# A change to a kernel

A Trainium2 kernel in raw Bass. Each change is traced through the code before it is run; then its result is given, and at the end why.

## The inputs

From the reference program:

~~~python
D_MODEL = 1024
BATCH = 1
SEQ = 512
DEPTH = 2
GRID_W = 64
CTX_LEN = 256
N_EVEN = (DEPTH + 1) // 2
N_ODD = DEPTH // 2
EPS = 1e-6
ML_HEADS = 4
ML_DK = 64
ML_DV = 128
ML_CHUNK = 64
SC_WIDTH = D_MODEL // 2
CONV_K = 3
HYB_SIZES = (ML_HEADS * ML_DK, ML_HEADS * ML_DK, ML_HEADS * ML_DV, ML_HEADS * ML_DV, 4 * ML_HEADS, SC_WIDTH, SC_WIDTH, SC_WIDTH)
HYB_IN = sum(HYB_SIZES)
HYB_OUT = ML_HEADS * ML_DV + SC_WIDTH
ATT_HEADS = 16
KV_HEADS = 4
HEAD_DIM = 64
ATT_IN = (ATT_HEADS + 2 * KV_HEADS) * HEAD_DIM
Q_BLOCK = 128
ROPE_THETA = 10000.0
MLP_HIDDEN = 4 * D_MODEL
MEM_LEN = 256
ROPE_THETA_2 = 500000.0
MLA_HEADS = 8
MLA_NOPE = 64
MLA_ROPE = 32
MLA_V = 64
MLA_Q_LORA = 384
MLA_KV_LORA = 256
DIFF_HEADS = 8
DIFF_D = 64
DIFF_ROT = DIFF_D // 4
MEM_HEADS = 4
MEM_HD = 128
N_BRANCH = 3
D_FF = 4 * D_MODEL
DEEPNORM_ALPHA = (2 * DEPTH) ** 0.25
DEEPNORM_BETA = (8 * DEPTH) ** -0.25
LN_EPS = 1e-5
MLA_OUT = MLA_HEADS * MLA_V
DIFF_QK = DIFF_HEADS * 2 * DIFF_D
def setup_inputs(seed=0):
    out = dict(first_inputs(seed))
    for name, value in second_inputs(seed + 1).items():
        if name != "x":
            out[name + "_2"] = value
    return out
def setup_inputs(seed=0):
    import zlib
    import numpy as np
    out = dict(_drawn_inputs(seed))
    spreads = {}
    factors = {'mlstm_norm_g': 5.931,
     'q_norm_g': 8.0,
     'k_norm_g': 8.0,
     'b_gate_2': 8.0,
     'mla_q_norm_2': 8.0,
     'mla_kv_norm_2': 8.0,
     'mla_w_uq_2': 3.527,
     'diff_lambda_2': 5.394,
     'diff_subln_2': 8.0}
    for name, (base, spread) in spreads.items():
        noise = np.random.default_rng([zlib.crc32(name.encode()), seed]).standard_normal(out[name].shape)
        drawn = base * np.exp(spread * noise) if base else spread * noise
        out[name] = __import__('jax').numpy.asarray(drawn.astype(out[name].dtype))
    for name, factor in factors.items():
        out[name] = (out[name] * factor).astype(out[name].dtype)
    return out
~~~

## The kernel

This version passes the check below. Parts that the changes do not touch are left out, as marked.

~~~python
from contextlib import ExitStack, contextmanager
import concourse.bass as bass
from concourse import mybir
F32, F32R, I32 = mybir.dt.float32, mybir.dt.float32r, mybir.dt.int32
ACT, ALU, AXX, AXXY = mybir.ActivationFunctionType, mybir.AluOpType, mybir.AxisListType.X, mybir.AxisListType.XY
P = 128
D, KT = 1024, 8
CTX, SEQ = 256, 512
TOK = CTX + SEQ
HALF = TOK // 2
X0 = CTX
EPS, LN_EPS = 1e-6, 1e-5
# ... lines 13 to 20 left out
QUARTERS = 4
# ... lines 22 to 26 left out
class Count:
    def __init__(self, credit=0):
        self.base, self.k = credit, 0
    def next(self, n=1):
        self.k += n
        return self.base + self.k
# ... lines 33 to 37 left out
        self.scored, self.exps_done, self.maxima_ready, self.combined = Count(), Count(), Count(), Count()
        self.high_done, self.low_ready, self.raw_done, self.turned_ready = Count(), Count(), Count(), Count()
        self.operands_ready, self.values_ready = Count(), Count()
        self.output_done, self.roots_done, self.diag_ready, self.scaled = Count(), Count(), Count(), Count()
class Tiles:
    def __init__(self, done, entered, free=None):
        self.done, self.entered, self.free = done, entered, free
# ... lines 45 to 49 left out
    def take(self, pe):
        b, uses = self.reserve()
        pe.wait_ge(self.free[b], uses)
        return b
    def look(self, eng):
        b = self.at % 4
        self.at += 1
        eng.wait_ge(self.done, self.count.next())
        return b
    def skip(self, n=1):
        self.at += n
        self.count.next(n)
@contextmanager
def repeat(eng, trips, tiles, n_tiles, counts=(), chain=None):
# ... lines 64 to 72 left out
    tiles.at = 0
# ... lines 74 to 85 left out
    tiles.at = 0
    for (c, s), (b, k) in zip(pairs, starts):
        c.base, c.k = b, k + trips * s
def build(nc, a, out, n_blocks, extra):
    with ExitStack() as ctx:
        def sb(name, shape, dt=F32):
            return ctx.enter_context(nc.sbuf_tensor(name, shape, dt))
        def sem(name):
            return ctx.enter_context(nc.semaphore(name))
        psum = ctx.enter_context(nc.psum_tensor("psum", [P, 8, 512], F32))
        X = sb("X", [P, KT, TOK])
        Hh, Hl = sb("Hh", [P, KT, TOK], F32R), sb("Hl", [P, KT, TOK], F32R)
        Gh, Gl = sb("Gh", [P, KT, TOK], F32R), sb("Gl", [P, KT, TOK], F32R)
        raw = sb("raw", [P, 2, WORDS])
        Wh, Wl = sb("Wh", [P, 2, WORDS], F32R), sb("Wl", [P, 2, WORDS], F32R)
        M = sb("M", [P, 4096])
# ... lines 102 to 107 left out
        S0, S1 = sb("S0", [P, 512]), sb("S1", [P, 512])
        tab = sb("tab", [P, 4 * SEQ])
        const = sb("const", [P, CONST_COLS])
        ident, ones, bones, rot0, rot1, rot2 = (const[:, i * P:(i + 1) * P] for i in range(6))
# ... lines 112 to 121 left out
        soft = sb("soft", [P, 12])
# ... lines 123 to 126 left out
        w_landed = [sem("w_landed0"), sem("w_landed1")]
        w_high, w_low = sem("w_high"), sem("w_low")
        tile_done = sem("tile_done")
        bank_free = [sem(f"bank_free{b}") for b in range(4)]
        acc_done, acc_free = sem("acc_done"), sem("acc_free")
        handed, hand_free = sem("handed"), sem("hand_free")
        v_chain, a_chain = sem("v_chain"), sem("a_chain")
        for_pe, for_act = sem("for_pe"), sem("for_act")
        consts_loaded = sem("consts_loaded")
        loaded, layer_loaded, stored = sem("loaded"), sem("layer_loaded"), sem("stored")
        masks_loaded = sem("masks_loaded")
        ada_landed = [sem(f"ada_landed{s}") for s in range(4)]
        stage_landed = [sem(f"stage_landed{s}") for s in range(ADA_SLOTS)]
        ada_used, ada_summed = sem("ada_used"), sem("ada_summed")
        x_final, loops_entered = sem("x_final"), sem("loops_entered")
        layer_used, rows_done, sines = sem("layer_used"), sem("rows_done"), sem("sines")
        scored, exps_done, maxima_ready, combined = sem("scored"), sem("exps_done"), sem("maxima_ready"), sem("combined")
        high_done, low_ready, raw_done, turned_ready = sem("high_done"), sem("low_ready"), sem("raw_done"), sem("turned_ready")
# ... lines 145 to 150 stand in the diff
        head_values_high, head_values_ready = sem("head_values_high"), sem("head_values_ready")
        head_high, head_summed = sem("head_high"), sem("head_summed")
        block = ctx.enter_context(nc.Block())
        ada_read = []
        started_at = {"first": [], "latent": []}
        names = dict(locals())
        pe_program(nc, block, names, n_blocks)
        @block.sync
        def _(sp):
            sp.dma_start(vec[:], a["vec"]).then_inc(consts_loaded, 16)
            sp.dma_start(const[:], a["const"]).then_inc(consts_loaded, 16)
            for n in range(ADA_FIRST):
                if n == 4:
                    for dst, src in ((X[:, :, 0:CTX], a["ctxT"].rearrange("(k p) t -> p k t", p=P)),
                                     (X[:, :, X0:TOK], a["xT"].rearrange("(k p) t -> p k t", p=P))):
# ... lines 166 to 190 left out
            for k in range(KT):
                sp.wait_ge(x_final, 3 * KT + k + 1)
                sp.dma_start(out[k * P:(k + 1) * P, :], X[:, k, X0:TOK]).then_inc(stored, 16)
# ... lines 194 to 197 left out
def pool_program(nc, block, v, n_blocks):
    raw, Wh, Wl, stage, soft = (v[n] for n in ("raw", "Wh", "Wl", "stage", "soft"))
    @block.gpsimd
    def _(pool):
        converted, shares = [0], Count()
# ... lines 203 to 207 left out
        def low_blocks(until):
            while converted[0] < until:
                n = converted[0]
                if n % 2 == 0 and until - n >= 4:
                    with pool.Fori(n // 2, until // 2) as i:
                        for s in range(2):
                            low_block(2 * i + s, s)
                    converted[0] = until // 2 * 2
                else:
# ... lines 217 to 229 stand in the diff
            s, j = n % 16 % 3, n % 2
            for c in range(2):
                e = stage[:, s, c * SEQ:(c + 1) * SEQ]
                pool.tensor_scalar(e, e, soft[:, 4 * j + 2 + c:4 * j + 3 + c], None, ALU.mult).then_inc(v["combined"], 1)
        low_blocks(n_blocks)
VEC, LVEC = {}, {}
# ... lines 236 to 247 left out
        lo, hi = max(t0, p0), min(t0 + n, p0 + pn)
# ... lines 249 to 260 left out
def hybrid_scratch(v):
    M = v["M"]
    return [M[:, i * TOK:(i + 1) * TOK] for i in (1, 2, 3)] + [M[:, 3328:4096]]
def gate_rows(v, d):
    M = v["M"]
# ... lines 266 to 272 left out
def latent_scratch(v):
    M = v["M"]
    kv, kv_sq, q_sq = ([M[:, t * SEQ:(t + 1) * SEQ] for t in ts] for ts in ((0, 1), (2, 3), (4, 5, 6)))
    return kv, kv_sq, q_sq, M[:, 7 * SEQ:8 * SEQ], v["sc"][:, 48:52], v["sc"][:, 52:56]
def layer_norm_scratch(v):
    M, sc = v["M"], v["sc"]
    scaled = [M[:, i * SEQ:(i + 1) * SEQ] for i in range(KT)]
# ... lines 280 to 282 left out
def norm_scratch(v, at):
    M = v["M"]
# ... lines 285 to 293 left out
def act_program(nc, block, v, n_blocks, extra):
    X, M, hand, raw, Wh, psum, vec, lvec, sc, tab = (v[n] for n in ("X", "M", "hand", "raw", "Wh", "psum", "vec", "lvec", "sc", "tab"))
    S0, S1, D32 = v["S0"], v["S1"], v["D32"]
    handed, hand_free, a_chain, for_act = v["handed"], v["hand_free"], v["a_chain"], v["for_act"]
    @block.scalar
    def _(act):
        tiles = Tiles(v["tile_done"], v["loops_entered"])
# ... lines 301 to 303 left out
        def next_weights():
# ... lines 305 to 307 left out
            act.activation(Wh[:, s], raw[:, s], ACT.Copy).then_inc(v["w_high"], 1)
# ... lines 309 to 328 left out
        def head_begun():
            nonlocal point
            for j, (t0, n) in enumerate(ALL_SEGS):
                b = tiles.look(act)
                act.activation(v["Gh"][0:64, 7, t0:t0 + n], psum[0:64, b, 0:n], ACT.Copy, scale=0.125).then_inc(v["head_high"], 1)
                act.activation(v["Kh"][0:64, t0:t0 + n], psum[64:128, b, 0:n], ACT.Copy).then_inc(v["head_high"], 1)
# ... lines 335 to 369 left out
        def shifted_layer_norm(bcol, residual, followed=True):
# ... lines 371 to 374 left out
            for k in range(KT):
                act.wait_ge(for_act, wants.next())
                bias = v["lvec"][:, bcol + k:bcol + k + 1]
# ... lines 378 to 388 left out
        def shifted_rms(segs, layer, which, at=1024):
# ... lines 390 to 397 left out
            scaled = norm_scratch(v, at)
# ... lines 399 to 454 left out
        for tt in range(6):
# ... lines 456 to 479 left out
        for h in range(ML_HEADS):
# ... lines 481 to 486 left out
            for group, n in ((0, CTX), (1, SEQ)):
                tiles.skip(2)
                for step, (kt, dirs) in enumerate(ML_KEYS[group]):
                    act.wait_ge(for_act, wants.next())
                    for d in dirs:
                        lo, hi, dg = ml_range(group, kt, d)
                        S, j = (S0, 0) if d == "f" else (S1, 1)
                        bias = dict(bias=v["acol"][:, j, kt, h:h + 1])
# ... lines 495 to 528 left out
        diff_counts = DiffCounts()
# ... lines 530 to 546 left out
        act.sem_inc(v["exps_done"], 2)
# ... lines 548 to 552 left out
def second_act(act, v, tiles, used, used_centred, give, from_bank, loop, l, mlp, shifted_layer_norm, wants,
               next_weights, diff_counts):
    lvec, sc, psum = v["lvec"], v["sc"], v["psum"]
    def gate_from(b, i, m):
        at = LVEC["b_gate"] + i * KT + m
        from_bank(b, SEQ, ACT.Sigmoid, bias=lvec[:, at:at + 1])
    def gate(i, m):
        gate_from(used(), i, m)
    def high_sums(ms):
        act.wait_ge(v["for_act"], wants.next())
        for m in ms:
            act.activation(v["Gh"][:, m, X0:TOK], v["M"][:, m * SEQ:(m + 1) * SEQ], ACT.Copy).then_inc(v["high_done"], 1)
# ... lines 565 to 576 left out
    kv, kv_sq, q_sq, _, _, _ = latent_scratch(v)
    act.wait_ge(v["layer_loaded"], 64 + 16 * l)
    def latent_queries(t):
# ... lines 580 to 582 left out
        act.activation(q_sq[t], psum[:, b, :], ACT.Square).then_inc(v["handed"], 1)
# ... lines 584 to 590 left out
    from_bank(tiles.look(act), 4, ACT.Sqrt, scale=1.0 / 256, bias=sc[:, 60:61])
# ... lines 592 to 600 left out
    diff_act(act, v, tiles, next_weights, gate_from, diff_counts)
    branch(1, False, True)
    memory_act(act, v, tiles, next_weights, gate, diff_counts)
# ... lines 604 to 611 left out
def attention_views(v):
    flat = v["stage"].rearrange("p s c -> p (s c)")
    exps = [flat[:, 1536 * s:1536 * (s + 1)] for s in range(2)]
    k32, k2 = v["tab"][:, 0:TOK], v["tab"][:, TOK:2 * TOK]
    M = v["M"]
    q_raw, q_sq = ([M[:, (t + j) * SEQ:(t + j + 1) * SEQ] for j in range(2)] for t in (2, 4))
# ... lines 618 to 624 stand in the diff
def attention_act(act, v, tiles, next_weights, counts):
# ... lines 626 to 638 stand in the diff
            act.activation(key_rows(Gh, Ph, i, u % 4), psum[:, b, :].rearrange("p (k q) -> p k q", q=P),
# ... lines 640 to 649 stand in the diff
            c = slice(j * HALF, (j + 1) * HALF)
            act.activation(k32[:, c], psum[:, b, 0:HALF], ACT.Copy)
            act.activation(k2[:, c], psum[:, b, 0:HALF], ACT.Square).then_inc(v["raw_done"], 1)
        next_weights()
    def queries(t):
        b = tiles.look(act)
        act.activation(q_raw[t], psum[:, b, :], ACT.Copy, scale=vec[:, VEC["qg"]:VEC["qg"] + 1])
        act.activation(q_sq[t], psum[:, b, :], ACT.Square).then_inc(v["raw_done"], 1)
        next_weights()
    def values():
        for j in range(2):
            b = tiles.look(act)
            act.activation(v_raw[:, j * HALF:(j + 1) * HALF], psum[:, b, 0:HALF], ACT.Copy).then_inc(v["raw_done"], 1)
        next_weights()
    def root(n):
        b = tiles.look(act)
        act.activation(roots[:, 0:n], psum[:, b, 0:n], ACT.Sqrt, scale=1.0 / 64, bias=v["sc"][:, 60:61]).then_inc(v["roots_done"], 1)
    def high_keys():
        act.activation(Kh[:], k32, ACT.Copy).then_inc(v["high_done"], 1)
    def high_queries(t):
        act.activation(Qh[:], q_raw[t], ACT.Copy).then_inc(v["high_done"], 1)
    def high_values():
        for c, n in ((0, 4), (4, 2)):
            b = tiles.look(act)
            act.activation(Vh[:, c:c + n, :], psum[:, b, 0:n * P].rearrange("p (k d) -> p k d", d=P), ACT.Copy).then_inc(v["high_done"], 1)
# ... lines 675 to 726 left out
def latent_act(act, v, tiles, from_bank, next_weights, gate_from, gate, counts):
    psum, X, stage, soft, S0 = (v[n] for n in ("psum", "X", "stage", "soft", "S0"))
    root_q = latent_scratch(v)[4]
    Hh, Gh, Kh, Qh, Vh = (v[n] for n in ("Hh", "Gh", "Kh", "Qh", "Vh"))
    def exps(n):
# ... lines 732 to 736 left out
        last.then_inc(v["exps_done"], 1)
    def raw_queries():
        b = tiles.look(act)
        act.activation(S0[0:96, :], psum[0:96, b, :], ACT.Copy, scale=96 ** -0.5).then_inc(v["raw_done"], 1)
    def keys_and_raw_values(head):
        b = tiles.look(act)
        r = 4 + 2 * (head % 2)
        act.activation(Kh[0:64, 0:SEQ], psum[0:64, b, :], ACT.Copy).then_inc(v["high_done"], 1)
        act.activation(X[:, r:r + 2, 0:CTX], psum[:, b, :].rearrange("p (a t) -> p a t", t=CTX), ACT.Copy).then_inc(v["raw_done"], 1)
    def high_queries():
        act.wait_ge(v["turned_ready"], counts.turned_ready.next())
        act.activation(Qh[0:96, :], S0[0:96, :], ACT.Copy).then_inc(v["high_done"], 1)
    def high_values():
        b = tiles.look(act)
        act.activation(Vh[:, 0:4, :], psum[:, b, :].rearrange("p (a d) -> p a d", d=P), ACT.Copy).then_inc(v["high_done"], 1)
    def high_weights(qt):
        b = tiles.look(act)
        act.activation(Hh[:, qt // 2:KT:2, qt % 2 * P:(qt % 2 + 1) * P], psum[:, b, :].rearrange("p (a q) -> p a q", q=P),
                       ACT.Copy).then_inc(v["high_done"], 1)
    def high_output(head):
        b = tiles.look(act)
        rows = slice(64 * (head % 2), 64 * (head % 2) + 64)
        act.activation(Gh[rows, head // 2, X0:TOK], psum[64:128, b, :], ACT.Copy).then_inc(v["high_done"], 1)
# ... lines 760 to 764 left out
    def high_twin(c):
        act.wait_ge(v["turned_ready"], counts.turned_ready.next())
        act.activation((Qh[:], Kh[:, 0:SEQ])[c].rearrange("p (a t) -> p a t", t=CTX), X[:, 2 * c:2 * c + 2, 0:CTX],
                       ACT.Copy).then_inc(v["high_done"], 1)
    take_twin(0, 64 ** -0.5)
    raw_queries()
    from_bank(tiles.look(act), 4, ACT.Sqrt, scale=1.0 / 384, bias=v["sc"][:, 60:61])
# ... lines 772 to 777 left out
        more, before = h < 7, h > 0
# ... lines 779 to 803 left out
def diff_act(act, v, tiles, next_weights, gate_from, counts):
    psum, X, stage, soft, S0, S1 = (v[n] for n in ("psum", "X", "stage", "soft", "S0", "S1"))
    Hh, Gh, Kh, Qh, Vh = (v[n] for n in ("Hh", "Gh", "Kh", "Qh", "Vh"))
    def halves(x):
        return x.rearrange("p (a t) -> p a t", t=CTX)
    def exps(n):
        s, j = n % 3, n % 2
        act.wait_ge(v["maxima_ready"], counts.maxima_ready.next())
        for c in range(2):
            last = act.activation(stage[:, s, c * SEQ:(c + 1) * SEQ], psum[:, 4 + 2 * j + c, :], ACT.Exp,
                                  bias=soft[:, 4 * j + c:4 * j + c + 1], accum_out=soft[:, 4 * j + 2 + c:4 * j + 3 + c])
# ... lines 815 to 835 left out
    def output():
        b = tiles.look(act)
        act.activation(S0[:], psum[:, b, :], ACT.Copy)
        act.activation(S1[:], psum[:, b, :], ACT.Square).then_inc(v["output_done"], 1)
# ... lines 840 to 846 left out
        more, before = h < 7, h > 0
# ... lines 848 to 890 left out
def memory_act(act, v, tiles, next_weights, gate, counts):
    psum, X, stage, soft, sc = (v[n] for n in ("psum", "X", "stage", "soft", "sc"))
    Hh, Gh, Kh, Qh, Vh = (v[n] for n in ("Hh", "Gh", "Kh", "Qh", "Vh"))
    def exps(h):
        for i in range(2):
            act.wait_ge(v["maxima_ready"], counts.maxima_ready.next())
            for a in range(2):
                c, q = 4 * (h % 2) + 2 * i + a, 2 * i + a
                last = act.activation(stage[:, h % 3, q * CTX:(q + 1) * CTX], psum[:, 4 + 2 * (h % 2) + i, a * CTX:(a + 1) * CTX], ACT.Exp,
                                      bias=soft[:, c:c + 1], accum_out=sc[:, 20 + c:21 + c])
        last.then_inc(v["exps_done"], 1)
    def high(dst, src):
        act.activation(dst, src, ACT.Copy).then_inc(v["high_done"], 1)
# ... lines 904 to 941 left out
def pe_program(nc, block, v, n_blocks):
    Hh, Hl, Gh, Gl, Wh, Wl = (v[n] for n in ("Hh", "Hl", "Gh", "Gl", "Wh", "Wl"))
    Ph, Pl, Qh, Ql, Kh, Kl, Vh, Vl = (v[n] for n in ("Ph", "Pl", "Qh", "Ql", "Kh", "Kl", "Vh", "Vl"))
    psum, S0, S1, M, tab, diag, onesr = (v[n] for n in ("psum", "S0", "S1", "M", "tab", "diag", "onesr"))
    ones, bones, ident, rot0, rot1, rot2 = (v[n] for n in ("ones", "bones", "ident", "rot0", "rot1", "rot2"))
    @block.tensor
    def _(pe):
        tiles = Tiles(v["tile_done"], v["loops_entered"], v["bank_free"])
        n_block, low, ready, acc = [0], Count(2 * QUARTERS), Count(), Count()
        repeated = [0]
        def blocks_started():
            return n_block[0] + repeated[0]
# ... lines 954 to 983 left out
            mm.then_inc(v["tile_done"], 1)
        def project_block(act, segs, per_k=None, ks=range(KT)):
# ... lines 986 to 988 left out
        def project_first(*segs_of):
# ... lines 990 to 1000 left out
                            mm.then_inc(v["tile_done"], 1)
        def exact(dst_rows, n, lhsT, rhs):
            b = tiles.take(pe)
            pe.matmul(psum[0:dst_rows, b, 0:n], lhsT, rhs, start=True, stop=True).then_inc(v["tile_done"], 1)
# ... lines 1005 to 1022 left out
                column_sums(tiles.take(pe), 0, S0).then_inc(v["tile_done"], 1)
# ... lines 1024 to 1034 left out
            column_sums(b, 12, last_squares(v)).then_inc(v["tile_done"], 1)
# ... lines 1036 to 1050 left out
            mm.then_inc(v["tile_done"], 1)
# ... lines 1052 to 1065 left out
                        mm.then_inc(v["tile_done"], 1)
# ... lines 1067 to 1090 left out
        def ada_products(q):
            b = tiles.take(pe)
            for j in range(2):
# ... lines 1094 to 1103 left out
                for k in range(KT):
                    rows = slice(32 * (k % 4), 32 * (k % 4) + 32)
# ... lines 1106 to 1110 left out
                    mm.then_inc(v["tile_done"], 1)
# ... lines 1112 to 1118 left out
            mm.then_inc(v["tile_done"], 1)
# ... lines 1120 to 1142 left out
                    mm.then_inc(v["tile_done"], 1)
# ... lines 1144 to 1168 left out
        for h in range(ML_HEADS):
# ... lines 1170 to 1184 left out
                        head_spread(tiles.take(pe), j, v["tile_done"])
# ... lines 1186 to 1189 left out
                head_sums(tiles.take(pe), v["tile_done"])
# ... lines 1191 to 1197 left out
            for group, g0, n in ((0, 0, CTX), (1, X0, SEQ)):
# ... lines 1199 to 1203 left out
                def values(kt, d, count):
# ... lines 1205 to 1211 left out
                    c, first, last = slice(lo, hi), d not in started, count
# ... lines 1213 to 1223 left out
                            True, True).then_inc(v["tile_done"], 1)
# ... lines 1225 to 1241 left out
                mm.then_inc(v["tile_done"], 1)
# ... lines 1243 to 1254 left out
        for part in parts:
            output_part((3,), *part)
        ada(point)
        for m in range(2, KT):
            project_block(G, ALL_SEGS)
        rms_stats(ALL_SEGS)
# ... lines 1261 to 1267 stand in the diff
        rms_stats(X_SEGS)
        mlp(X_SEGS)
        for l in range(2):
            _, kv_sq, q_sq, kv_diag, _, _ = latent_scratch(v)
            def square_sums(squares):
                wait_ready()
                column_sums(tiles.take(pe), 0, squares).then_inc(v["tile_done"], 1)
            if l == 0:
                project_first(X_SEGS)
                project_block(H, X_SEGS)
            else:
                project_first(X_SEGS, X_SEGS)
            project_block(H, X_SEGS)
            square_sums(kv_sq[0])
            project_block(H, X_SEGS)
# ... lines 1283 to 1288 left out
            exact(P, 2, ones[0:64, :], v["sc"][0:64, 16:18])
            project_block(H, X_SEGS)
            project_block(H, X_SEGS)
            wait_ready()
            cq = [tuple(g[:, 4 + t, X0:TOK] for g in G) for t in range(3)]
            latent_pe(pe, v, tiles, weights, project_block, mm3, exact, cq, n_block, lambda: square_sums(q_sq[0]), diff_counts, blocks_started)
            tools = tiles, weights, project, project_block, wait_ready, mm3, psum, v["tile_done"]
            branch(pe, tools, H, G, True, lambda: None)
            last_spread = diff_pe(pe, v, tiles, weights, project_block, mm3, exact, diff_counts)
            branch(pe, tools, H, G, False, last_spread)
            memory_pe(pe, v, tiles, project_block, mm3, diff_counts)
            branch(pe, tools, H, G, True, lambda: None)
            for m in range(KT):
                project_block(G, X_SEGS, per_k=1 if m == 0 else 0, ks=OUT_ORDER)
                centre(m)
# ... lines 1304 to 1318 stand in the diff
            pe.wait_ge(v["operands_ready"], counts.operands_ready.next())
        for c in range(2):
            k = slice(c * HALF, (c + 1) * HALF)
            for i, (x, y) in enumerate(((Qh, Kh), (Qh, Kl), (Ql, Kh))):
                for a in range(2):
                    rows = slice(64 * a, 64 * a + 64)
                    mm = pe.matmul(psum[:, 4 + 2 * a + c, 0:HALF], x[rows, q], y[rows, k], start=i == 0, stop=i == 2)
                    if i == 2:
                        mm.then_inc(v["scored"], 1)
# ... lines 1328 to 1341 stand in the diff
            pe.wait_ge(v["values_ready"], counts.values_ready.next())
        dst = psum[:, b, :].rearrange("p (a q) -> p a q", a=2)
        for kt in range(6):
            w = [g[:, 2 * kt:2 * kt + 2, 0:CTX] if kt < 4 else p[:, kt - 4, :].rearrange("p (a q) -> p a q", a=2)
                 for g, p in zip(G, (Ph, Pl))]
            mm = mm3(dst, (Vh[:, kt, :], Vl[:, kt, :]), w, kt == 0, kt == 5)
        mm.then_inc(v["tile_done"], 1)
    def keys():
        project_block(H, ALL_SEGS)
    def queries():
        project_block(H, X_SEGS)
# ... lines 1353 to 1363 left out
        mm.then_inc(v["tile_done"], 1)
# ... lines 1365 to 1369 left out
    def rotated_keys():
        pe.wait_ge(v["keys_scaled"], keys_scaled.next())
# ... lines 1372 to 1374 left out
    def turned_values():
        pe.wait_ge(v["raw_done"], counts.raw_done.next(2))
        for c, n in ((0, 4), (4, 2)):
            b = tiles.take(pe)
            for i in range(n):
                mm = pe.transpose(psum[:, b, i * P:(i + 1) * P], v_raw[:, (c + i) * P:(c + i + 1) * P], ident)
            mm.then_inc(v["tile_done"], 1)
    project_first(ALL_SEGS, X_SEGS)
# ... lines 1383 to 1388 left out
    square_sums(1)
    turned_values()
    for g in range(4):
        more = g < 3
        for u in range(8):
# ... lines 1394 to 1402 stand in the diff
                rotated_queries(1)
                if more:
                    keys()
            if u == 1 and g == 2:
                turned_values()
            if more:
# ... lines 1409 to 1414 left out
                    queries()
                if u == 5:
                    rotated_keys()
                if u == 6:
                    rotated_queries(0)
# ... lines 1420 to 1428 stand in the diff
    Ph, Pl, Wh, Wl = (v[n] for n in ("Ph", "Pl", "Wh", "Wl"))
    def scores(n):
        j = n % 2
        v["started_at"]["latent"].append(blocks_started())
        pe.wait_ge(v["exps_done"], counts.exps_done.next())
        for c in range(2):
            q = slice((2 * j + c) * P, (2 * j + c + 1) * P)
            mm3(psum[:, 4 + 2 * j + c, :], (Qh[0:96, q], Ql[0:96, q]), (Kh[0:96, 0:SEQ], Kl[0:96, 0:SEQ]),
                True, True).then_inc(v["scored"], 1)
    def queries():
# ... lines 1439 to 1442 left out
        for k in range(3):
            mm = mm3(psum[0:96, b, :], (uq[0][:, k], uq[1][:, k]), cq[k], k == 0, k == 2)
        mm.then_inc(v["tile_done"], 1)
# ... lines 1446 to 1454 left out
        mm.then_inc(v["tile_done"], 1)
    def turned_values(head):
        b = tiles.take(pe)
        for tt in range(4):
            mm = pe.transpose(psum[:, b, tt * P:(tt + 1) * P], X[:, 4 + 2 * (head % 2) + tt // 2, tt % 2 * P:(tt % 2 + 1) * P], ident)
        mm.then_inc(v["tile_done"], 1)
    def turned_weights(n):
        for c in range(2):
            b = tiles.take(pe)
            pe.wait_ge(v["combined"], counts.combined.next())
# ... lines 1465 to 1467 left out
            mm.then_inc(v["tile_done"], 1)
    def output():
        b = tiles.take(pe)
        pe.wait_ge(v["values_ready"], counts.values_ready.next())
        pe.wait_ge(v["low_ready"], counts.low_ready.next())
        dst = psum[:, b, :].rearrange("p (a t) -> p a t", a=2)
        for kt in range(4):
            mm = mm3(dst, (Vh[:, kt, :], Vl[:, kt, :]), tuple(x[:, 2 * kt:2 * kt + 2, 0:CTX] for x in (Hh, Hl)), kt == 0, kt == 3)
        mm.then_inc(v["tile_done"], 1)
# ... lines 1477 to 1486 left out
        more, before = h < 7, h > 0
# ... lines 1488 to 1511 left out
def diff_pe(pe, v, tiles, weights, project_block, mm3, exact, counts):
    psum, X, stage, S1, diag = (v[n] for n in ("psum", "X", "stage", "S1", "diag"))
    Hh, Hl, Qh, Ql, Kh, Kl, Vh, Vl = (v[n] for n in ("Hh", "Hl", "Qh", "Ql", "Kh", "Kl", "Vh", "Vl"))
    ones, ident, rot2 = v["ones"], v["ident"], v["rot2"]
    def scores(n):
        j, q = n % 2, slice(n % 4 * P, (n % 4 + 1) * P)
        pe.wait_ge(v["exps_done"], counts.exps_done.next())
        for i, (x, y) in enumerate(((Qh, Kh), (Qh, Kl), (Ql, Kh))):
            for c in range(2):
                rows = slice(64 * c, 64 * c + 64)
# ... lines 1522 to 1524 left out
    def turned_weights(n, b=None):
        b = tiles.take(pe) if b is None else b
        pe.wait_ge(v["combined"], counts.combined.next())
        for kt in range(4):
            mm = pe.transpose(psum[:, b, kt * P:(kt + 1) * P], stage[:, n % 3, kt * P:(kt + 1) * P], ident)
        mm.then_inc(v["tile_done"], 1)
# ... lines 1531 to 1536 left out
        for tt in range(4):
            mm = pe.transpose(psum[:, b, tt * P:(tt + 1) * P], X[:, 6 + tt // 2, tt % 2 * P:(tt % 2 + 1) * P], ident)
        mm.then_inc(v["tile_done"], 1)
    def output():
        b = tiles.take(pe)
        pe.wait_ge(v["values_ready"], counts.values_ready.next())
        pe.wait_ge(v["low_ready"], counts.low_ready.next())
        dst = psum[:, b, :].rearrange("p (a t) -> p a t", a=2)
        for kt in range(4):
            mm = mm3(dst, (Vh[:, kt, :], Vl[:, kt, :]), tuple(x[:, 2 * kt:2 * kt + 2, 0:CTX] for x in (Hh, Hl)), kt == 0, kt == 3)
        mm.then_inc(v["tile_done"], 1)
# ... lines 1548 to 1552 left out
        mm.then_inc(v["tile_done"], 1)
# ... lines 1554 to 1559 left out
        (turned, turned_use), (b, use) = tiles.reserve(), tiles.reserve()
# ... lines 1561 to 1567 left out
        mm.then_inc(v["tile_done"], 1)
# ... lines 1569 to 1573 left out
        for tt in range(2):
            mm = pe.transpose(psum[:, b, tt * P:(tt + 1) * P], X[:, 6, tt * P:(tt + 1) * P], ident)
        mm.then_inc(v["tile_done"], 1)
# ... lines 1577 to 1580 left out
            pe.matmul(psum[:, b, :], ones, diag[:].rearrange("p b q -> p (b q)"), start=True, stop=True).then_inc(v["tile_done"], 1)
        return issue
    for h in range(8):
        more, before = h < 7, h > 0
# ... lines 1585 to 1613 left out
def memory_pe(pe, v, tiles, project_block, mm3, counts):
    psum, X, stage, ident = (v[n] for n in ("psum", "X", "stage", "ident"))
# ... lines 1616 to 1633 left out
            mm.then_inc(v["tile_done"], 1)
    def output(h):
        b = tiles.take(pe)
        pe.wait_ge(v["values_ready"], counts.values_ready.next())
        pe.wait_ge(v["low_ready"], counts.low_ready.next())
        dst = psum[:, b, :].rearrange("p (a t) -> p a t", a=2)
        for kt in range(2):
            at = 4 * (h % 2) + 2 * kt
            mm = mm3(dst, (Vh[:, kt, :], Vl[:, kt, :]), tuple(x[:, at:at + 2, 0:CTX] for x in H), kt == 0, kt == 1)
        mm.then_inc(v["tile_done"], 1)
# ... lines 1644 to 1646 left out
        for tt in range(2):
            mm = pe.transpose(psum[:, b, tt * P:(tt + 1) * P], X[:, 6, tt * P:(tt + 1) * P], ident)
        mm.then_inc(v["tile_done"], 1)
# ... lines 1650 to 1666 left out
def branch(pe, tools, H, G, paired, between=None):
    tiles, weights, project, project_block, wait_ready, mm3, psum, tile_done = tools
    for m in range(0, KT, 2):
# ... lines 1670 to 1675 left out
        if begun:
# ... lines 1677 to 1679 left out
            def half(w, j):
# ... lines 1681 to 1702 left out
def dve_program(nc, block, v, a, out):
    X, M, tab, hand, psum, S0, S1 = (v[n] for n in ("X", "M", "tab", "hand", "psum", "S0", "S1"))
    Hh, Hl, Gh, Gl, Kh, Kl, Qh, Ql, Vh, Vl, Ph, Pl = (v[n] for n in ("Hh", "Hl", "Gh", "Gl", "Kh", "Kl", "Qh", "Ql", "Vh", "Vl", "Ph", "Pl"))
    vec, lvec, mod, sc, ident, ones, diag, acol = (v[n] for n in ("vec", "lvec", "mod", "sc", "ident", "ones", "diag", "acol"))
    D32, selh, masks, arow = v["D32"], v["selh"], v["masks"], v["arow"]
    chain_sem = v["v_chain"]
    @block.vector
    def _(dve):
        tiles = Tiles(v["tile_done"], v["loops_entered"])
# ... lines 1712 to 1714 left out
        def do(ins):
            ins.then_inc(chain_sem, 1)
            dve.wait_ge(chain_sem, chain.next())
        def tt(dst, x, y, op):
            do(dve.tensor_tensor(dst, x, y, op))
# ... lines 1720 to 1731 left out
        def take(n, p=slice(0, P)):
            dve.wait_ge(v["handed"], took.next())
            s = slot[0] % 2
            slot[0] += 1
            return hand[p, s, 0:n]
        def give_back():
            dve.sem_inc(v["hand_free"], 1)
        def look():
            b = tiles.look(dve)
            return b
        def free(b):
            dve.sem_inc(v["bank_free"][b], 1)
        def tt_last(b, dst, x, y, op):
            dve.tensor_tensor(dst, x, y, op).then_inc(v["bank_free"][b], 1)
# ... lines 1746 to 1768 left out
        def rms(segs, layer, which, at=1024):
# ... lines 1770 to 1785 left out
            for k in range(KT + 1):
                if k < KT:
                    for lo, hi, c in parts:
                        if k == 0:
                            dve.wait_ge(v["spread_done"], spread.next())
                        last = dve.scalar_tensor_tensor(out=T[k % 3][:, lo:hi], in0=X[:, k, lo:hi], scalar=A[:, 8 * c + k:8 * c + k + 1],
                                                        in1=psum[:, 5 - c, 0:hi - lo], op0=ALU.mult, op1=ALU.mult)
                    last.then_inc(v["for_act"], 1)
                if k > 0:
                    dve.wait_ge(v["handed"], took.next())
                    for lo, hi, c in parts:
                        last = dve.scalar_tensor_tensor(out=Hl[:, k - 1, lo:hi], in0=T[(k - 1) % 3][:, lo:hi],
# ... lines 1798 to 1838 left out
        def layer_norm(gcol, bcol, residual, followed=True):
# ... lines 1840 to 1857 left out
            for k in range(KT + followed):
# ... lines 1859 to 1867 left out
                if k > 0 and followed:
                    dve.wait_ge(v["handed"], took.next())
                    last = dve.scalar_tensor_tensor(out=Hl[:, k - 1, X0:TOK], in0=T[(k - 1) % 4], scalar=lvec[:, bcol + k - 1:bcol + k],
# ... lines 1871 to 1876 left out
        def add_gated(m, segs, part, followed=False):
            for t0, n in segs:
                b = look()
                if part is None:
                    last = dve.scalar_tensor_tensor(out=X[:, m, t0:t0 + n], in0=X[:, m, t0:t0 + n], scalar=1.0, in1=psum[:, b, 0:n],
                                                    op0=ALU.mult, op1=ALU.add)
                else:
                    for lo, hi, c in parts_of(t0, n):
                        last = dve.scalar_tensor_tensor(out=X[:, m, lo:hi], in0=psum[:, b, lo - t0:hi - t0], scalar=mod[:, part, m, c:c + 1],
# ... lines 1886 to 2178 left out
        diff_counts = DiffCounts()
# ... lines 2180 to 2232 left out
        for l in range(2):
            dve.wait_ge(v["layer_loaded"], 64 + 16 * l)
            kv, kv_sq, q_sq, kv_diag, root_q, root_kv = latent_scratch(v)
# ... lines 2236 to 2266 left out
            dve.tensor_tensor(kv_diag.rearrange("p (b q) -> p b q", q=P), ident.unsqueeze(1).broadcast_to([P, 4, P]),
                              root_kv.unsqueeze(2).broadcast_to([P, 4, P]), ALU.mult).then_inc(v["for_pe"], 1)
# ... lines 2269 to 2298 left out
            def low_sums(ms):
                for m in ms:
                    dve.wait_ge(v["high_done"], diff_counts.high_done.next())
# ... lines 2302 to 2335 left out
            for m in range(KT):
                b = look()
                stt(X[:, m, X0:TOK], X[:, m, X0:TOK], ALPHA, psum[:, b, :], ALU.mult, ALU.add)
# ... lines 2339 to 2343 left out
                add_gated(m, X_SEGS, None, followed=True)
                centred_sums(m)
            layer_norm(LVEC["ln2_g"], LVEC["ln2_b"], False, followed=l == 0)
            dve.sem_inc(v["layer_used"], 1)
def attention_dve(dve, v, look, free, do, tt, tt_last, ts, stt, counts):
    psum, vec, S0, ident, M = (v[n] for n in ("psum", "vec", "S0", "ident", "M"))
# ... lines 2350 to 2355 stand in the diff
        for a in range(2):
            dve.wait_ge(v["scored"], counts.scored.next(3 if a == 0 else 1))
            do(dve.tensor_reduce(neg[:, a:a + 1], psum[:, 4 + 2 * a:6 + 2 * a, 0:HALF], AXXY, ALU.max, negate=True))
            dve.tensor_tensor(bias[:, a:a + 1], neg[:, a:a + 1], root_q[g % 2][t][:, 2 * qt + a:2 * qt + a + 1],
# ... lines 2360 to 2366 stand in the diff
        for i in range(3):
            b = look()
            high()
            low, bank = key_rows(Gl, Pl, i, u % 4), psum[:, b, :].rearrange("p (k q) -> p k q", q=P)
            if i < 2:
                tt_last(b, low, bank, key_rows(Gh, Ph, i, u % 4).bitcast(F32), ALU.subtract)
            else:
# ... lines 2374 to 2391 stand in the diff
            dve.wait_ge(v["raw_done"], counts.raw_done.next())
            free(b)
    def inverse_roots(g, t):
        b = look()
        dve.wait_ge(v["roots_done"], counts.roots_done.next())
        free(b)
        n = 14 if t == 0 else 8
        do(dve.reciprocal(roots[:, 0:n], roots[:, 0:n]))
        ts(root_q[g % 2][t], roots[:, n - 8:n], 64 ** -0.5, ALU.mult)
        if t == 0:
            dve.tensor_tensor(diag, ident.unsqueeze(1).broadcast_to([P, 6, P]), roots[:, 0:6].unsqueeze(2).broadcast_to([P, 6, P]),
                              ALU.mult).then_inc(v["diag_ready"], 1)
    def scale_keys():
        for j in range(2):
            b = look()
            k = k32[:, j * HALF:(j + 1) * HALF]
            stt(k, k, vec[:, VEC["kg"]:VEC["kg"] + 1], psum[:, b, 0:HALF], ALU.mult, ALU.mult)
            free(b)
        dve.sem_inc(v["keys_scaled"], 1)
# ... lines 2411 to 2418 left out
    def low_queries(t):
        high()
        dve.tensor_tensor(Ql[:], q_raw[t], Qh[:].bitcast(F32), ALU.subtract).then_inc(v["operands_ready"], 1)
# ... lines 2422 to 2441 left out
    for g in range(4):
        more = g < 3
        for u in range(8):
# ... lines 2445 to 2447 left out
            combine(u)
            if u == 3:
                low_queries(1)
            if u == 7 and more:
                low_keys()
# ... lines 2453 to 2460 stand in the diff
                turn(q_raw[1])
                if more:
                    raw_taken(2)
            if u == 1 and g == 2:
                low_values()
            if more:
# ... lines 2467 to 2473 left out
                if u == 5:
                    turn(k32[:, X0:TOK])
                if u == 6:
                    turn(q_raw[0])
                    inverse_roots(g + 1, 1)
# ... lines 2479 to 2484 stand in the diff
    Hh, Hl, Gh, Gl, Kh, Kl, Qh, Ql, Vh, Vl = (v[n] for n in ("Hh", "Hl", "Gh", "Gl", "Kh", "Kl", "Qh", "Ql", "Vh", "Vl"))
    X = v["X"]
    sinM, cosM, sinD, cosD = tables
    def maxima(n):
        j = n % 2
        dve.wait_ge(v["scored"], counts.scored.next(2))
        largest = soft[:, 4 * j:4 * j + 2]
        do(dve.tensor_reduce(largest, psum[:, 4 + 2 * j:6 + 2 * j, :], AXX, ALU.max, negate=True))
        dve.tensor_tensor(largest, largest, root_q[:, 2 * j:2 * j + 2], ALU.mult).then_inc(v["maxima_ready"], 1)
    def divide(n):
        s, j = n % 3, n % 2
        dve.wait_ge(v["exps_done"], counts.exps_done.next())
        over = soft[:, 4 * j + 2:4 * j + 4]
        dve.reciprocal(over, over).then_inc(v["shares_ready"], 1)
    def high():
        dve.wait_ge(v["high_done"], counts.high_done.next())
# ... lines 2501 to 2515 left out
    def low_keys(first=False):
# ... lines 2517 to 2543 left out
    def low_output(head):
        b = look()
        high()
        rows = slice(64 * (head % 2), 64 * (head % 2) + 64)
# ... lines 2548 to 2563 left out
        hi, lo = (x.rearrange("p (a t) -> p a t", t=CTX) for x in ((Qh[:], Ql[:]), (Kh[:, 0:SEQ], Kl[:, 0:SEQ]))[c])
# ... lines 2565 to 2580 left out
        more, before = h < 7, h > 0
# ... lines 2582 to 2610 left out
def diff_dve(dve, v, look, free, do, tt, tt_last, ts, stt, tables, neg_lam, gain, gate, for_pe, counts):
    psum, X, stage, soft, S0, ident = (v[n] for n in ("psum", "X", "stage", "soft", "S0", "ident"))
    Hh, Hl, Gh, Gl, Kh, Kl, Qh, Ql, Vh, Vl = (v[n] for n in ("Hh", "Hl", "Gh", "Gl", "Kh", "Kl", "Qh", "Ql", "Vh", "Vl"))
# ... lines 2614 to 2623 left out
    def combine(n):
# ... lines 2625 to 2629 left out
        first, second = stage[:, s, 0:SEQ], stage[:, s, SEQ:2 * SEQ]
# ... lines 2631 to 2633 left out
    def high():
        dve.wait_ge(v["high_done"], counts.high_done.next())
# ... lines 2636 to 2656 left out
        hi, lo = ((Qh[:], Ql[:]), (Kh[:, 0:SEQ], Kl[:, 0:SEQ]))[c]
# ... lines 2658 to 2678 left out
        dve.sem_inc(v["scaled"], 1)
# ... lines 2680 to 2684 left out
    for h in range(8):
        more, before = h < 7, h > 0
# ... lines 2687 to 2726 left out
        else:
            low_memory()
            operands_complete()
            first = gate()
# ... lines 2731 to 2743 left out
def memory_dve(dve, v, look, free, do, tt, ts, stt, gate, for_pe, counts):
    psum, stage, soft, sc = (v[n] for n in ("psum", "stage", "soft", "sc"))
    Hh, Hl, Gh, Gl, Kh, Kl, Qh, Ql, Vh, Vl = (v[n] for n in ("Hh", "Hl", "Gh", "Gl", "Kh", "Kl", "Qh", "Ql", "Vh", "Vl"))
# ... lines 2747 to 2758 left out
            dve.tensor_scalar(e, e, over[:, q:q + 1], None, ALU.mult).then_inc(v["combined"], 1)
    def low(dst, src, hi):
# ... lines 2761 to 2818 left out
    def block(m, cols, rows=slice(None), width=P):
# ... lines 2820 to 2822 left out
        return block(np.concatenate(cols, axis=1), 0)
# ... lines 2824 to 2880 left out
        first = branch(0, slice(0, 512), True)
# ... lines 2882 to 2979 left out
~~~

## The check

Each version is built for the chip and then run in the instruction-level simulator with its race detector on. The run must end, and the outputs must be finite and agree with the reference within bounds. A version can fail by a data race, a semaphore race, a deadlock, NaN or inf, wrong values, a read of memory that it has not written, or a refusal by the build. The simulator fills memory that was never written with NaN and refuses most reads of bytes that still belong to an earlier tile. The race detector takes semaphore waits and drains, with what follows from them, as order. Queue order serves between TensorE's matmuls and transposes, except in the row-tile case below; on another engine it does not order a compute instruction's write after an earlier compute instruction's read, whatever the distance. It also counts as data races, when nothing orders them, two engines on one PSUM bank and 32-partition quadrant, reads included; two matmuls from different row tiles of one tiling mode into one bank and quadrant; and two Pool instructions in which different Q7 cores both read or both write the same 16 partitions, the cores being counted from each operand's start partition. A wait on an engine's compute instruction covers its earlier compute instructions. Most reads of SBUF or PSUM bytes last written under another tensor's name are refused, padding included.

## Change 1, to the kernel above

~~~diff
--- before.py
+++ after.py
@@ -145,6 +145,7 @@
         operands_ready, values_ready = sem("operands_ready"), sem("values_ready")
         output_done, roots_done, diag_ready, scaled = sem("output_done"), sem("roots_done"), sem("diag_ready"), sem("scaled")
         keys_scaled = sem("keys_scaled")
+        sums_inverted, sums_copied, outputs_scaled = sem("sums_inverted"), sem("sums_copied"), sem("outputs_scaled")
         shares_ready = sem("shares_ready")
         spread_done, squared = sem("spread_done"), sem("squared")
         value_block_done, head_values_done = sem("value_block_done"), sem("head_values_done")
@@ -217,13 +218,6 @@
                     low_block(n, n % 2)
                     converted[0] += 1
         pool.sem_inc(v["w_low"], 2 * QUARTERS)
-        exp, total = attention_views(v)[0], attention_views(v)[8]
-        for u, started in enumerate(v["started_at"]["first"]):
-            low_blocks(started + 2)
-            pool.wait_ge(v["shares_ready"], shares.next())
-            for a in range(2):
-                e = exp[u % 2][:, TOK * a:TOK * (a + 1)]
-                pool.tensor_scalar(e, e, total[u % 2][:, a:a + 1], None, ALU.mult).then_inc(v["combined"], 1)
         for n, started in enumerate(v["started_at"]["latent"]):
             low_blocks(started + 2)
             pool.wait_ge(v["shares_ready"], shares.next())
@@ -618,7 +612,7 @@
     v_raw = M[:, 6 * SEQ:6 * SEQ + TOK]
     soft = v["ada_sum"][:, 0, :]
     root_q = [[soft[:, 20 + 16 * p + 8 * t:28 + 16 * p + 8 * t] for t in range(2)] for p in range(2)]
-    return exps, k32, k2, q_raw, q_sq, v_raw, soft[:, 12:14], soft[:, 14:16], (soft[:, 16:18], soft[:, 66:68]), soft[:, 52:66], root_q
+    return exps, k32, k2, q_raw, q_sq, v_raw, soft[:, 12:14], soft[:, 14:16], [soft[:, 68 + 2 * s:70 + 2 * s] for s in range(4)], soft[:, 52:66], root_q
 def key_rows(wide, narrow, i, qt):
     q = slice(qt % 2 * P, (qt % 2 + 1) * P)
     return wide[:, 4 * i:4 * i + 4, q] if i < 2 else narrow[:].rearrange("p k (a q) -> p (k a) q", a=2)[:, :, q]
@@ -626,13 +620,14 @@
     psum, vec = v["psum"], v["vec"]
     Gh, Ph, Kh, Qh, Vh = (v[n] for n in ("Gh", "Ph", "Kh", "Qh", "Vh"))
     exp, k32, k2, q_raw, q_sq, v_raw, neg, bias, total, roots, root_q = attention_views(v)
+    scaled = Count()
     def exps(g, u):
         t, qt = u // 4, u % 4
         for a in range(2):
             act.wait_ge(v["maxima_ready"], counts.maxima_ready.next())
             e = exp[u % 2][:, TOK * a:TOK * (a + 1)].rearrange("p (c k) -> p c k", c=2)
             act.activation(e, psum[:, 4 + 2 * a:6 + 2 * a, 0:HALF], ACT.Exp, scale=root_q[g % 2][t][:, 2 * qt + a:2 * qt + a + 1],
-                           bias=bias[:, a:a + 1], accum_out=total[u % 2][:, a:a + 1]).then_inc(v["exps_done"], 1)
+                           bias=bias[:, a:a + 1], accum_out=total[u % 4][:, a:a + 1]).then_inc(v["exps_done"], 1)
     def high_weights(u):
         for i in range(3):
             b = tiles.look(act)
@@ -640,10 +635,10 @@
                            ACT.Copy).then_inc(v["high_done"], 1)
     def high_output(g, t, half):
         b = tiles.look(act)
-        mine, q = slice(64 * (g % 2), 64 * (g % 2) + 64), slice(X0 + 256 * half, X0 + 256 * half + 256)
-        for a in range(2):
-            act.activation(Gh[64 * a:64 * a + 64, 2 * g + t, q], psum[mine, b, 256 * a:256 * a + 256],
-                           ACT.Copy).then_inc(v["high_done"], 1)
+        act.activation(v["S1"][:, 256:512], psum[:, b, 0:256], ACT.Copy).then_inc(v["sums_copied"], 1)
+        tiles.skip()
+        act.wait_ge(v["outputs_scaled"], scaled.next())
+        act.activation(Gh[:, 2 * g + t, X0 + 256 * half:X0 + 256 * half + 256], v["S1"][:, 0:256], ACT.Copy).then_inc(v["high_done"], 1)
     def keys():
         for j in range(2):
             b = tiles.look(act)
@@ -1261,7 +1256,7 @@
         mlp(ALL_SEGS)
         rms_stats(ALL_SEGS)
         diff_counts = DiffCounts()
-        attention_pe(pe, v, tiles, project_block, project_first, mm3, exact, diff_counts, blocks_started)
+        attention_pe(pe, v, tiles, project_block, project_first, mm3, exact, diff_counts)
         wait_ready()
         for m in range(KT):
             project_block(G, X_SEGS)
@@ -1304,15 +1299,15 @@
             layer_stats()
             mlp(X_SEGS, centre)
             layer_stats()
-def attention_pe(pe, v, tiles, project_block, project_first, mm3, exact, counts, blocks_started):
+def attention_pe(pe, v, tiles, project_block, project_first, mm3, exact, counts):
     psum, hand, ident, ones, bones, rot0 = (v[n] for n in ("psum", "hand", "ident", "ones", "bones", "rot0"))
     H, G, Ph, Pl = (v["Hh"], v["Hl"]), (v["Gh"], v["Gl"]), v["Ph"], v["Pl"]
     Qh, Ql, Kh, Kl, Vh, Vl = (v[n] for n in ("Qh", "Ql", "Kh", "Kl", "Vh", "Vl"))
     exp, k32, k2, q_raw, q_sq, v_raw = attention_views(v)[:6]
-    keys_scaled = Count()
+    total = attention_views(v)[8]
+    keys_scaled, inverted = Count(), Count()
     def scores(g, u):
         q = slice(u % 4 * P, (u % 4 + 1) * P)
-        v["started_at"]["first"].append(blocks_started())
         if g or u:
             pe.wait_ge(v["exps_done"], counts.exps_done.next(2))
         if u % 4 == 0:
@@ -1328,14 +1323,21 @@
     def turned_weights(u):
         for i in range(3):
             b = tiles.take(pe)
-            if i == 0:
-                pe.wait_ge(v["combined"], counts.combined.next(2))
             for k in range(2):
                 for a in range(2):
                     at = TOK * a + (2 * i + k) * P
                     mm = pe.transpose(psum[:, b, (2 * k + a) * P:(2 * k + a + 1) * P], exp[u % 2][:, at:at + P], ident)
             mm.then_inc(v["tile_done"], 1)
-    def output(first_of_values):
+    def spread_sums(pair):
+        b = tiles.take(pe)
+        pe.wait_ge(v["sums_inverted"], inverted.next(2))
+        for j in range(2):
+            for a in range(2):
+                mm = pe.matmul(psum[64 * a:64 * a + 64, b, j * P:(j + 1) * P], total[2 * (pair % 2) + j][:, a:a + 1].broadcast_to([P, 64]),
+                               ident, start=True, stop=True)
+        mm.then_inc(v["tile_done"], 1)
+    def output(pair, first_of_values):
+        spread_sums(pair)
         b = tiles.take(pe)
         pe.wait_ge(v["low_ready"], counts.low_ready.next(2))
         if first_of_values:
@@ -1394,9 +1396,9 @@
             scores(g, u)
             if u % 2:
                 if u > 1:
-                    output(u == 3 and g % 2 == 0)
+                    output((u - 3) // 2, u == 3 and g % 2 == 0)
                 elif g > 0:
-                    output(False)
+                    output(3, False)
             if g or u:
                 turned_weights(u - 1)
             if u == 0:
@@ -1420,9 +1422,9 @@
                     square_sums(1)
                     if g == 1:
                         keys()
-    counts.exps_done.next(2)
+    pe.wait_ge(v["exps_done"], counts.exps_done.next(2))
     turned_weights(7)
-    output(False)
+    output(3, False)
 def latent_pe(pe, v, tiles, weights, project_block, mm3, exact, cq, n_block, query_sums, counts, blocks_started):
     psum, X, stage, S0, ident, rot1 = (v[n] for n in ("psum", "X", "stage", "S0", "ident", "rot1"))
     Hh, Hl, Qh, Ql, Kh, Kl, Vh, Vl = (v[n] for n in ("Hh", "Hl", "Qh", "Ql", "Kh", "Kl", "Vh", "Vl"))
@@ -2350,6 +2352,7 @@
     Gh, Gl, Ph, Pl, Kh, Kl, Qh, Ql, Vh, Vl = (v[n] for n in ("Gh", "Gl", "Ph", "Pl", "Kh", "Kl", "Qh", "Ql", "Vh", "Vl"))
     exp, k32, k2, q_raw, q_sq, v_raw, neg, bias, total, roots, root_q = attention_views(v)
     cosA, sinA = M[:, 0:SEQ], M[:, SEQ:2 * SEQ]
+    scaled = Count()
     diag = v["hand"][:].rearrange("p s c -> p (s c)")[:, 0:TOK].rearrange("p (b q) -> p b q", q=P)
     def maxima(g, u):
         t, qt = u // 4, u % 4
@@ -2360,7 +2363,7 @@
                               ALU.mult).then_inc(v["maxima_ready"], 1)
     def combine(u):
         dve.wait_ge(v["exps_done"], counts.exps_done.next(2))
-        dve.reciprocal(total[u % 2], total[u % 2]).then_inc(v["shares_ready"], 1)
+        dve.reciprocal(total[u % 4], total[u % 4]).then_inc(v["sums_inverted"], 1)
     def high(n=1):
         dve.wait_ge(v["high_done"], counts.high_done.next(n))
     def low_weights(u):
@@ -2374,18 +2377,22 @@
                 tt(low, bank, key_rows(Gh, Ph, i, u % 4).bitcast(F32), ALU.subtract)
         free(b)
         dve.sem_inc(v["low_ready"], 1)
+    def scaled_output(g):
+        b = look()
+        dve.wait_ge(v["sums_copied"], scaled.next())
+        free(b)
+        b = look()
+        mine = slice(64 * (g % 2), 64 * (g % 2) + 64)
+        for a in range(2):
+            rows = slice(64 * a, 64 * a + 64)
+            out = dve.tensor_tensor(v["S1"][rows, 0:256], psum[mine, b, 256 * a:256 * a + 256], v["S1"][rows, 256:512], ALU.mult)
+        out.then_inc(v["outputs_scaled"], 1)
+        dve.wait_ge(v["outputs_scaled"], scaled.k)
+        free(b)
     def low_output(g, t, half):
-        b = look()
-        mine, q = slice(64 * (g % 2), 64 * (g % 2) + 64), slice(X0 + 256 * half, X0 + 256 * half + 256)
-        high(2)
-        rows = slice(0, 64), slice(64, P)
-        dve.tensor_tensor(Gl[rows[0], 2 * g + t, q], psum[mine, b, 0:256], Gh[rows[0], 2 * g + t, q].bitcast(F32), ALU.subtract)
-        low, bank, hi = Gl[rows[1], 2 * g + t, q], psum[mine, b, 256:512], Gh[rows[1], 2 * g + t, q].bitcast(F32)
-        if (g, t, half) == (3, 1, 1):
-            tt(low, bank, hi, ALU.subtract)
-            free(b)
-        else:
-            tt_last(b, low, bank, hi, ALU.subtract)
+        q = slice(X0 + 256 * half, X0 + 256 * half + 256)
+        high()
+        do(dve.tensor_tensor(Gl[:, 2 * g + t, q], v["S1"][:, 0:256], Gh[:, 2 * g + t, q].bitcast(F32), ALU.subtract))
     def raw_taken(n=1):
         for _ in range(n):
             b = look()
@@ -2453,8 +2460,10 @@
                 low_queries(0)
             if u % 2:
                 if u > 1:
+                    scaled_output(g)
                     low_output(g, (u - 3) // 4, (u - 3) // 2 % 2)
                 elif g > 0:
+                    scaled_output(g - 1)
                     low_output(g - 1, 1, 1)
                 low_weights(u - 1)
             if u == 0:
@@ -2479,6 +2488,7 @@
                     if g == 1:
                         raw_taken(2)
     low_weights(7)
+    scaled_output(3)
     low_output(3, 1, 1)
 def latent_dve(dve, v, look, free, do, tt, tt_last, ts, tables, root_q, query_roots, gate, for_pe, counts):
     psum, stage, soft, S0, S1 = (v[n] for n in ("psum", "stage", "soft", "S0", "S1"))
~~~

### Trace

1. The hunks.
- H1: semaphores `sums_inverted`, `sums_copied`, `outputs_scaled` added.
- H2: the Pool loop that scaled `exp` by `total` goes, with its `shares_ready` waits, `combined` increments and `low_blocks(started + 2)` calls.
- H3: `total` becomes four slots, `soft[:, 68:70]` to `soft[:, 74:76]` of `ada_sum[:, 0, :]`.
- H4: `accum_out=total[u % 4]`.
- H5: `high_output` copies a bank to `S1[:, 256:512]`, skips a tile, waits `outputs_scaled`, copies `S1[:, 0:256]` to `Gh`; one `high_done`.
- H6, H7: `blocks_started` and `started_at["first"]` dropped.
- H8: `combined` wait dropped from `turned_weights`; `spread_sums` added, one more PSUM tile per `output`.
- H9, H10: `output` gets `pair`; the final `exps_done` count becomes a wait.
- H11 to H15: VectorE `combine` increments `sums_inverted`; `scaled_output` added; `low_output` reads `S1`.

2. Removed Pool block. It took 32 `shares_ready` waits and gave 64 `combined`. VectorE no longer gives those 32 and TensorE no longer counts those 64, so the latent counts shift together. Are weights starved? `low_blocks` is cumulative through `converted[0]`, so `low_blocks(started + 2)` for the first latent step now converts every block of the attention phase. The body of `low_block` is left out. No `shares_ready` wait stands ahead of those conversions.

3. `turned_weights(u - 1)` reads `exp[(u-1) % 2]` without the `combined` wait. `scores(g, u)` precedes it and waits `exps_done.next(2)`: at (0,1) the value 2, the two exps of step 0; at (3,7) the value 62. The last call waits for 64 through H10. Overwrite: exps of step n+2 write the same slot after `maxima_ready`, which follows `scored` from `scores(n+2)`, issued on TensorE behind the transposes of step n; a wait on a TensorE instruction covers its earlier ones. Both directions are ordered.

4. Tile counts. TensorE takes two tiles per `output`. ScalarE does `look` plus `skip`; VectorE does two `look` calls in `scaled_output`, none in `low_output`, and frees each bank once. Sixteen outputs: three in each group, three late ones at u=1, one at the end. `scaled` runs 1 to 16 on both engines; `dve.wait_ge(outputs_scaled, scaled.k)` waits for its own increment. `high_done` is one given, one taken.

5. `sums_inverted`. 32 increments, 16 waits of 2. With n = 8g+u: the output at (0,3) waits 2 and reads `total[0]`, `total[1]`, inverted by `combine(0)`, `combine(1)`. At (1,1) the fourth wait is 8: `pair=3`, slots 2 and 3, steps 6 and 7. The last waits 32. Can it deadlock? VectorE runs `combine(n-2)` two iterations before the `scaled_output` that needs this tile; the wait is met early.

6. Overwrite of `total`. `spread_sums` in iteration n (odd) reads the slots of steps n-3 and n-2. Step n+1 rewrites slot (n-3) % 4, after `scored` from `scores(n+1)`, issued behind `spread_sums`. Step n itself writes slot n % 4, at n=3 slot 3, not 0 or 1. The reciprocal of step n-4 precedes `maxima(n)` on VectorE, whose `maxima_ready` increment covers it. Columns 68 to 75 avoid `root_q` (20 to 51) and `roots` (52 to 65). The width of `ada_sum` is left out.

7. Values. `lhsT` is `total` broadcast to [128, 64], `rhs` is `ident`: out[m, q] = total[q, a], at rows 64a, columns jP. Step j of the pair is query tile j, and the output bank holds head a in columns 256a, queries j·128+q. `scaled_output` multiplies `psum[mine, b, 256a:256a+256]` by `S1[rows a, 256:512]`, which matches. Unnormalised exps are at most 1 and the sum at least about 1, so the reciprocal is finite.

8. The four spread matmuls. All use contraction partitions 0 to 127, so one row tile; outputs at partitions 0 and 64 are column tiles. Each has `start=True, stop=True`; the Trainium skill, page "PSUM — Partial Sum Buffer", states that the first flag clears bits, not data, so columns 0:128 survive the j=1 matmul. The stationary operand has column step 0; the Trainium skill does not say that this is refused, so it stays an open risk.

9. Banks. ScalarE reads the spread bank; VectorE frees it after `sums_copied`. The output bank is read by VectorE alone and freed after its wait on `outputs_scaled`, which covers both multiplies. Each multiply has one PSUM input and one SBUF input. The two write disjoint partitions of `S1`.

10. `S1[:, 256:512]`. Output k+1: ScalarE writes it; VectorE read it in output k. ScalarE waited `outputs_scaled` at k before, so the write follows the read.

11. `S1[:, 0:256]`. VectorE writes it in output k+1. ScalarE's read in output k incremented `high_done`, taken by `high()` in `low_output`. VectorE's own read in `low_output` is wrapped in `do`, which waits for completion. The read by ScalarE follows `outputs_scaled`. Closed on all three sides. Other users of `S1` in the attention phase: none is printed; earlier readers sit in left-out lines.

12. `Gh[:, 2g+t, X0+...]` uses columns from 256 up; `key_rows` uses columns 0:256 of `Gh`, so no overlap. `low_output` no longer frees a bank or signals `low_ready`, as before it gave only `free`; the last one ends in `do`, so a later plain increment follows its completion.

13. Cycle check in an odd iteration n. TensorE: `scores(n)`, spread tile, output tile (needs `low_ready` for steps n-3, n-2), three transposed tiles. The output's wait now precedes `turned_weights(n-1)` exactly as in the old order. With four banks, the fifth tile needs the spread bank, freed at the start of `scaled_output`, ahead of `low_weights(u - 1)`. VectorE needs ScalarE's `high_output`, which must look at tiles in TensorE order; ScalarE's loop is left out. `maxima(n)` does not depend on the new tiles. The call `low_weights(u - 1)` under `if u % 2` covers the even steps; the place of the odd ones is left out. No cycle appears in the printed lines.

14. A lost order from Pool: `high_weights` overwrites `Gh` key rows read by the previous output; that order runs through `tile_done` on TensorE and is untouched. Pool's first write to `stage` in the latent phase follows `shares_ready`, after `exps_done` of that phase.

15. Forecast. No printed line shows a fault. The riskiest new access is ScalarE's write to `S1[:, 256:512]` against VectorE's earlier read, closed by `act.wait_ge(v["outputs_scaled"], scaled.next())`. The open risks are the step-0 stationary operand and the unseen width of `ada_sum`. The version should pass.

Verdict before the run: it passes the check (chance of passing: 72 in 100).

### Result

The version passed the check. It also gave the right result on a Trainium2 chip.

## Why change 1 passed

A near version failed with a data race:

~~~text
PsumBankConflict: PSUM bank conflict (core 0): DVE READ(psum) and the earlier PE WRITE(psum) both use PSUM bank 4, partitions 0-31, and nothing orders them: the earlier instruction is PE instruction #6354 and engine DVE is only synchronized with PE instructions through #6352.
Prior Instruction I-5960 :  PE Matmult wait:S[sums_inverted]>=2 out=[dt.float32@psum_set+2432:[[4096, 64], [1, 128]]] in=[dt.float32@const_set:[[772, 128], [1, 128]], dt.float32@ada_sum_set+68:[[512, 128], [0, 64]]] start_tensor_calc=True stop_tensor_calc=True tile_size=(128, 64) tile_position=(0, 0) 
[cut]
~~~

From that version to this one (the hunks that bear on the fault; 2 others are left out):

~~~diff
--- before.py
+++ after.py
@@ -636,9 +635,8 @@
                            ACT.Copy).then_inc(v["high_done"], 1)
     def high_output(g, t, half):
+        b = tiles.look(act)
+        act.activation(v["S1"][:, 256:512], psum[:, b, 0:256], ACT.Copy).then_inc(v["sums_copied"], 1)
         tiles.skip()
-        act.wait_ge(v["sums_spread"], scaled.next())
-        act.activation(v["S1"][:, 256:512].rearrange("p (j q) -> p j q", q=P), psum[:, 4:6, HALF:SEQ],
-                       ACT.Copy).then_inc(v["sums_copied"], 1)
-        act.wait_ge(v["outputs_scaled"], scaled.k)
+        act.wait_ge(v["outputs_scaled"], scaled.next())
         act.activation(Gh[:, 2 * g + t, X0 + 256 * half:X0 + 256 * half + 256], v["S1"][:, 0:256], ACT.Copy).then_inc(v["high_done"], 1)
     def keys():
@@ -1332,16 +1330,14 @@
             mm.then_inc(v["tile_done"], 1)
     def spread_sums(pair):
+        b = tiles.take(pe)
         pe.wait_ge(v["sums_inverted"], inverted.next(2))
-        if scaled.k:
-            pe.wait_ge(v["outputs_scaled"], scaled.k)
-        scaled.next()
         for j in range(2):
             for a in range(2):
-                mm = pe.matmul(psum[64 * a:64 * a + 64, 4 + j, HALF:SEQ], total[2 * (pair % 2) + j][:, a:a + 1].broadcast_to([P, 64]),
+                mm = pe.matmul(psum[64 * a:64 * a + 64, b, j * P:(j + 1) * P], total[2 * (pair % 2) + j][:, a:a + 1].broadcast_to([P, 64]),
                                ident, start=True, stop=True)
-        mm.then_inc(v["sums_spread"], 1)
+        mm.then_inc(v["tile_done"], 1)
     def output(pair, first_of_values):
+        spread_sums(pair)
         b = tiles.take(pe)
-        spread_sums(pair)
         pe.wait_ge(v["low_ready"], counts.low_ready.next(2))
         if first_of_values:
@@ -2384,6 +2380,8 @@
     def scaled_output(g):
         b = look()
+        dve.wait_ge(v["sums_copied"], scaled.next())
+        free(b)
+        b = look()
         mine = slice(64 * (g % 2), 64 * (g % 2) + 64)
-        dve.wait_ge(v["sums_copied"], scaled.next())
         for a in range(2):
             rows = slice(64 * a, 64 * a + 64)
~~~

The easiest place to break was the PSUM destination of `spread_sums`. The near version wrote `psum[64 * a:64 * a + 64, 4 + j, HALF:SEQ]`, the spare columns of the score banks; the message's offset 2432 is 4·512 + 384, bank 4 at column `HALF`. Its wait `sums_inverted>=2` marks the first output, at g=0, u=3, issued just behind `scores`. The VectorE reader is likely the `tensor_reduce` of `psum[:, 4 + 2 * a:6 + 2 * a, 0:HALF]` in `maxima`, which waits on `scored` alone: synchronized through #6352, while the spread matmul is #6354.

The rule comes from the message and from the Trainium skill, page "PSUM — Partial Sum Buffer": two engines on one bank and quadrant collide even at disjoint columns. In the passing version `maxima` keeps that read, and between `scores` and that read no printed matmul writes banks 4 to 7.

This version takes a rotating bank with `b = tiles.take(pe)`, one of 0 to 3, as `b = self.at % 4` in `look` and the four `bank_free` semaphores show (the body of `reserve` is left out). `take` waits for the bank to be free, ScalarE's `tiles.look(act)` waits on `tile_done`, and VectorE calls `free(b)` only after `dve.wait_ge(v["sums_copied"], scaled.next())`.

The trace in hindsight. Steps 4 and 9 decided it: tile counts agree on three engines and the spread bank is freed after `sums_copied`. The trace never set that bank against score banks 4 to 7, and step 15 named `S1[:, 256:512]` as riskiest instead. Step 5's "two iterations before the `scaled_output`" fails for the sixteenth output: its wait of 32 is met by `combine(7)` in the last iteration, still ahead of `scaled_output(3)`. Steps 2, 6, 11 and 13 rested partly on left-out lines. The build and the chip run settle the step-0 stationary operand for this kernel, and the pass settles that columns 68 to 75 fit in `ada_sum`.

To carry over. When a change adds a matmul output in PSUM, list every engine that touches that bank and quadrant, at any columns, and find the wait that orders each against the new write; spare columns of a bank in use are not free space.
